# A change to a kernel

A Trainium2 kernel in raw Bass. Each change is traced through the code before it is run; then its result is given, and at the end why.

## The inputs

From the reference program:

~~~python
D_MODEL = 1024
BATCH = 1
SEQ = 512
DEPTH = 2
CTX_LEN = 256
GRID_W = 64
N_MIXERS = 4
MLP_HIDDEN = 4 * D_MODEL
N_MOD = 6
NORM_EPS = 1e-6
NEG_INF = -1e30
ATTN_HEADS = 16
ATTN_KV_HEADS = 4
ATTN_GROUP = ATTN_HEADS // ATTN_KV_HEADS
HEAD_DIM = D_MODEL // ATTN_HEADS
WINDOW = 128
ATTN_BLOCK = 128
ROPE_BASE = 10000.0
ROPE_AXIS_DIM = HEAD_DIM // 2
ROPE_FREQS = ROPE_AXIS_DIM // 2
GLA_HEADS = 4
GLA_KEY_DIM = D_MODEL // 2
GLA_VAL_DIM = D_MODEL
GLA_DK = GLA_KEY_DIM // GLA_HEADS
GLA_DV = GLA_VAL_DIM // GLA_HEADS
GLA_GATE_RANK = 16
GLA_TAU = 16.0
SCAN_CHUNK = 64
RWKV_HEAD_SIZE = 64
RWKV_HEADS = D_MODEL // RWKV_HEAD_SIZE
RWKV_DECAY_RANK = 64
RWKV_AAA_RANK = 64
RWKV_GATE_RANK = 128
RWKV_LN_EPS = 64e-5
L2_EPS = 1e-12
HGRN_EXPAND = 128
HGRN_HEADS = D_MODEL // HGRN_EXPAND
HGRN_FORGET_DIM = HGRN_HEADS * HGRN_EXPAND
HGRN_IN_DIM = D_MODEL // HGRN_HEADS
N_ATTN_LAYERS = (DEPTH + 3) // N_MIXERS
N_GLA_LAYERS = (DEPTH + 2) // N_MIXERS
DEPTH_2 = 1
CHUNK = 64
def setup_inputs(seed=0):
    out = dict(first_inputs(seed))
    for name, value in second_inputs(seed + 1).items():
        if name != "x":
            out[name + "_2"] = value
    return out
def setup_inputs(seed=0):
    import zlib
    import numpy as np
    out = dict(_drawn_inputs(seed))
    spreads = {}
    factors = {'g_post_mix': 3.098,
     'g_pre_mlp': 3.933,
     'g_post_mlp': 3.417,
     'attn_sink': 8.0,
     'gla_g_norm': 5.267,
     'mix_norm_gain_2': 5.508,
     'b_gate_2': 8.0,
     'q_gain_2': 8.0,
     'k_gain_2': 8.0,
     'rel_bias_2': 7.785,
     'ssm_lambda_re_2': 188.592,
     'ssm_lambda_im_2': 10.226,
     'ssm_log_step_2': 3.302,
     'ssm_b_re_2': 23.326,
     'ssm_b_im_2': 21.641,
     'ssm_c_re_2': 23.464,
     'ssm_c_im_2': 23.508,
     'b_glu_2': 36.629,
     'group_bias_2': 64.0,
     'expert_bias_2': 64.0,
     'ffn_norm_gain_2': 8.0}
    for name, (base, spread) in spreads.items():
        noise = np.random.default_rng([zlib.crc32(name.encode()), seed]).standard_normal(out[name].shape)
        drawn = base * np.exp(spread * noise) if base else spread * noise
        out[name] = jnp.asarray(drawn.astype(out[name].dtype))
    for name, factor in factors.items():
        out[name] = (out[name] * factor).astype(out[name].dtype)
    return out
~~~

## The kernel

This version passes the check below. Parts that the changes do not touch are left out, as marked.

~~~python
from contextlib import ExitStack
import concourse.bass as bass
import numpy as np
from concourse import mybir
F32 = mybir.dt.float32
FR = mybir.dt.float32r
I32 = mybir.dt.int32
ALU = mybir.AluOpType
ACT = mybir.ActivationFunctionType
AX = mybir.AxisListType
P = 128
D = 1024
# ... lines 13 to 43 left out
def schedule():
# ... lines 45 to 47 left out
    def dense(name, col, which=0, row=0):
        tiles.append((True, name, which, row, col))
# ... lines 50 to 52 left out
    for t in (8, 9, 0, 1, 2, 3, 4, 5, 6, 7, 10, 11):
        dense("attn_w_qkv", t * P)
        for _ in range(rides_after(t)):
            mod(0, next(rides))
    dense("attn_w_o", 0)
    for t in range(KT):
        if t < KT - 1:
            dense("attn_w_o", (t + 1) * P)
        for _ in range(3 if t < 4 else 2):
            mod(0, next(rides))
    for i in range(MLP_STEPS):
        for t in range(16):
            if t < 8:
                dense("w_mlp_in", (8 * i + t) * P)
            else:
                dense("w_mlp_out", (t - 8) * P, row=i * D)
            if t < 12:
                mod(1, 12 * i + t)
    for h in range(-1, GLA_HEADS):
        if h + 1 < GLA_HEADS:
            dense("gla_w_in", 512 + (h + 1) * P)
            dense("gla_w_in", (h + 1) * P)
        if h >= 0:
            for v in range(2):
                dense("gla_w_in", 2 * D + h * GLA_DV + v * P)
        if h + 1 < GLA_HEADS:
            for v in range(2):
                dense("gla_w_in", D + (h + 1) * GLA_DV + v * P)
    for t in range(KT):
        dense("gla_w_o", t * P)
    for i in range(MLP_STEPS):
        for t in range(KT):
            dense("w_mlp_in", (8 * i + t) * P, 1)
        for t in range(KT):
            dense("w_mlp_out", t * P, 1, i * D)
    for t in range(4):
        dense("w_in_2", 1536 + t * P)
    for half in range(2):
        for t in (2 * half, 2 * half + 1):
            dense("w_in_2", t * P)
            dense("w_in_2", 512 + t * P)
        for t in (2 * half, 2 * half + 1):
            dense("w_in_2", 1024 + t * P)
    for t in range(16):
        dense("w_in_2", 2048 + t * P)
    for t in range(2):
        dense("w_glu_2", 2 * t * P)
    for t in range(KT):
        dense("w_branch_2", t * P)
    for t in range(KT):
        dense("w_out_2", t * P)
    for g in range(EXPERT_GROUPS):
        for e in range(EXPERTS_PER):
            for name in ("w_e_gate_2", "w_e_up_2"):
                for t in range(2):
                    dense(name, t * P, EXPERTS_PER * g + e)
        for t in range(KT):
            dense("w_e_down_2", t * P, 0, g * D)
    return tiles
class At:
    def __init__(self, kinds):
        self.kinds = kinds
        self.u = self.d = self.n = 0
        self.it = None
        self.per = (0, 0, 0)
    def enter(self, it, u, d, n):
        self.it, self.per = it, (u, d, n)
    def leave(self, trips):
        self.u += (trips - 1) * self.per[0]
        self.d += (trips - 1) * self.per[1]
        self.n += (trips - 1) * self.per[2]
        self.it, self.per = None, (0, 0, 0)
    def next_dense(self):
        self.u += 1
        self.d += 1
        self.to_dense()
    def to_dense(self):
        while self.u < len(self.kinds) and not self.kinds[self.u]:
            self.u += 1
    def _times(self, static, per, mod):
        if self.it is None or per == 0:
            return static
        assert per % mod == 0
        return self.it * (per // mod) + static
    def tile(self, add=1):
        return self._times(self.u // RING + add, self.per[0], RING)
    def landed(self):
        if self.it is None:
            return 16 * (self.u // RING + 1)
        return self.it * (16 * (self.per[0] // RING)) + 16 * (self.u // RING + 1)
    def dense(self, add):
        return self._times(self.d + add, self.per[1], 1)
    def group(self, add=1):
        return self._times(self.n + add, self.per[2], 1)
    def bank_uses(self):
        return self._times(self.n // BANKS, self.per[2], BANKS)
def parts_of(tokens):
    return [(0, LAT, 0), (LAT, T, 1)] if tokens == T else [(0, LAT, 0)]
def cuts_of(tokens):
    return [(0, 384), (384, 768)] if tokens == T else [(0, 512)]
# ... lines 153 to 158 stand in the diff
    QUADS = []
    for c in range(CELLS):
        QUADS += [(c, 0), (c, 1)] + [(c - 1, 4), (c - 1, 5)] * (c > 0) + [(c, 2), (c, 3)]
    QUADS += [(CELLS - 1, 4), (CELLS - 1, 5)]
    with ctx:
        sem_cache = {}
        def sem(name):
            if name not in sem_cache:
                sem_cache[name] = ctx.enter_context(nc.semaphore(name))
            return sem_cache[name]
        def sb(stack, name, shape, dt=F32):
            return stack.enter_context(nc.sbuf_tensor(name, shape, dt))
        X = sb(ctx, "X", [P, KT, T])
        with ExitStack() as s0:
            PT = sb(s0, "PT", [P, PT_RING, 512])
            QB = sb(s0, "QB", [P, 2, 4, P], FR)
            SPREAD = sb(s0, "SPREAD", [P, 4, P])
            RC = sb(s0, "RC", [P, 2, 2, P])
            RCT = sb(s0, "RCT", [64, 512])
            RCS = sb(s0, "RCS", [64, 16])
            OU = sb(s0, "OU", [P, 2, 2, P])
        with ExitStack() as s7:
            PAIRS = sb(s7, "PAIRS", [P, KT, T])
        with ExitStack() as s9:
            G = sb(s9, "G", [P, 2, CELLS, KT, P], FR)
            HTOK = sb(s9, "HTOK", [P, 2, LAT // P, D], FR)
            HT = sb(s9, "HT", [P, 2, KT, P], FR)
        with ExitStack() as s10:
            GPLACE = sb(s10, "GPLACE", [P, 2, CELLS, KT, P])
            MW1 = sb(s10, "MW1", [P, 2, 4, TILE], FR)
        HH = sb(ctx, "HH", [P, KT, T], FR)
        HL = sb(ctx, "HL", [P, KT, T], FR)
        with ExitStack() as s8:
            A2F = sb(s8, "A2F", [P, 2, KT, T])
        A2 = sb(ctx, "A2", [P, 2, KT, T], FR)
        AH, AL = A2[:, 0, :, :], A2[:, 1, :, :]
        with ExitStack() as s11:
            MRAW = sb(s11, "MRAW", [P, ERING, TILE])
        RAW = sb(ctx, "RAW", [P, RING, TILE])
        WH = sb(ctx, "WH", [P, WRING, TILE], FR)
        WL = sb(ctx, "WL", [P, WRING, TILE], FR)
        TQ = sb(ctx, "TQ", [P, 2, T])
        TR = sb(ctx, "TR", [P, T])
        VECS = sb(ctx, "VECS", [P, NVEC])
        ROWS = sb(ctx, "ROWS", [P, NROW])
        CONST = sb(ctx, "CONST", [P, 4 * P])
        MOD = sb(ctx, "MOD", [P, 96, 2])
        MODT = sb(ctx, "MODT", [P, 20, 2])
        AMP = sb(ctx, "AMP", [P, 4, KT, 2])
        GATE = sb(ctx, "GATE", [P, 4, KT, 2])
        EPSV = sb(ctx, "EPSV", [P, 1])
        QUARTER = sb(ctx, "QUARTER", [P, 1])
        SSMP = sb(ctx, "SSMP", [P, 13, 16])
        NIL = sb(ctx, "NIL", [P, 1])
        IDENT, ONES, SWAP, HALVES = (CONST[:, i * P:(i + 1) * P] for i in range(4))
        def s6_small():
            return (3 * KT * 20 + 14 * 16 + 64 + 8 + 8 + P + 16 + 16 + 24 + 32 + 8 + 8 + 8 + 32 + 32)
        def vec(name, i=0, n=1):
            at = VEC[name][0] + i
            return VECS[:, at:at + n]
        with ExitStack() as s1:
            KDH = sb(s1, "KDH", [P, KV_HEADS, T], FR)
            KDL = sb(s1, "KDL", [P, KV_HEADS, T], FR)
            VF = sb(s1, "VF", [P, T // P, KV_HEADS, 2 * HD])
            COND = sb(s1, "COND", [P, 2, D])
            MPROD = sb(s1, "MPROD", [P, D])
            COS = sb(s1, "COS", [P, LAT])
            SIN = sb(s1, "SIN", [P, LAT])
            BAND = sb(s1, "BAND", [P, 3 * P])
            BANDF = sb(s1, "BANDF", [P, 2, P], FR)
            IDF = sb(s1, "IDF", [P, P], FR)
            TOP = sb(s1, "TOP", [P, 2, GROUP])
            SHIFT = sb(s1, "SHIFT", [P, 2, GROUP], FR)
            SINKS = sb(s1, "SINKS", [P, GROUP, GROUP])
            PICK = sb(s1, "PICK", [P, P], FR)
            DELTA = sb(s1, "DELTA", [P, 2, GROUP, GROUP])
            NEGSINK = sb(s1, "NEGSINK", [P, KV_HEADS, GROUP])
            SINKD = sb(s1, "SINKD", [P, KV_HEADS, GROUP, GROUP])
            COLS = sb(s1, "COLS", [P, 2])
        with ExitStack() as s3:
# ... lines 239 to 248 left out
            S = sb(s3, "S", [P, 4, GLA_DV])
# ... lines 250 to 393 left out
        hi_done = sem("weight_high")
# ... lines 395 to 425 left out
        def split_high(act, at, nxt):
# ... lines 427 to 432 left out
            nxt.next_dense()
# ... lines 434 to 437 left out
        def split_low(dve, nxt):
            if nxt.u >= NRING:
                return
            w = nxt.d % WRING
            dve.wait_ge(hi_done, nxt.dense(1))
            dve.tensor_tensor(WL[:, w, :], RAW[:, nxt.u % RING, :], WH[:, w, :].bitcast(F32), ALU.subtract
                              ).then_inc(raw_done[nxt.u % RING], 1)
            nxt.next_dense()
# ... lines 446 to 471 left out
        def feature_tiles_by_k(pe, at, xh, xl, cuts, ready, tiles=1, also=None):
            todo = []
            for t in range(tiles):
                at.to_dense()
# ... lines 476 to 508 left out
        def keep_clock(pe, n, out):
            for _ in range(n):
# ... lines 511 to 626 left out
        def after(name, per=1, base=0):
            return lambda e, k: e.wait_ge(sem(name), base + per * (k + 1))
        def Xk(tokens):
            return lambda k: X[:, k, 0:tokens]
        def Yk(tokens):
            return lambda k: Y[:, k, 0:tokens]
        def blocks():
            out, first = [], 0
            for g in range(KV_HEADS):
                for b in (0, 1, 4, 2, 3, 5):
                    near = [kb for kb in (b - 1, b, b + 1) if 0 <= kb < LAT // P] if b < LAT // P else []
                    keys = near + [4, 5]
                    out.append((len(out), g, b, near, keys, first))
                    first += len(keys)
            return out
        WORK = blocks()
        def values_through(n):
            return WORK[n][5] + len(WORK[n][4])
        def queries(g, b):
            return A2[:, :, 2 * g:2 * g + 2, b * P:(b + 1) * P]
        def rope_splits(r):
            return 2 * (r + 1)
        block = ctx.enter_context(nc.Block())
        @block.sync
        def _(sp):
            sp.dma_start(COND[:, :, :], a["cond"]).then_inc(sem("cond_landed"), 16)
            sp.dma_start(VECS[:, :], a["vec"]).then_inc(loads, 16)
            sp.dma_start(CONST[:, :], a["const"]).then_inc(loads, 16)
            sp.dma_start(ROWS[:, :], a["row"]).then_inc(loads, 16)
            for i in range(RING):
                sp.dma_start(RAW[:, i, :], a["stream"][i]).then_inc(raw_full[i], 16)
            for k in range(KT):
                sp.dma_start(X[:, k, :], a["x"][:, k, :]).then_inc(sem(f"x_landed{k // 4}"), 16)
            sp.dma_start(COS[:, :], a["rope"][:, 0:LAT]).then_inc(rope_loads, 16)
            sp.dma_start(SIN[:, :], a["rope"][:, LAT:2 * LAT]).then_inc(rope_loads, 16)
            sp.dma_start(BAND[:, :], a["rope"][:, 2 * LAT:]).then_inc(rope_loads, 16)
            rounds = NRING // RING
            with sp.Fori(1, rounds) as r:
                for i in range(RING):
                    sp.wait_ge(raw_done[i], r)
                    sp.dma_start(RAW[:, i, :], a["stream"][bass.ds(r * RING + i, 1)].rearrange("o p n -> (o p) n")
                                 ).then_inc(raw_full[i], 16)
            for t in range(RING * rounds, NRING):
                sp.wait_ge(raw_done[t % RING], t // RING)
                sp.dma_start(RAW[:, t % RING, :], a["stream"][t]).then_inc(raw_full[t % RING], 16)
            sp.wait_ge(sem("route"), ROUTE_CELLS)
            group_of = [sp.value_load(GROUP_OF[0:1, c:c + 1], min_val=0, max_val=EXPERT_GROUPS - 1) for c in range(CELLS)]
            for i in range(RING):
                sp.wait_ge(raw_done[i], RING_USES[i])
            for i, (c, kind) in enumerate(QUADS):
                for t in range(4):
                    j = 4 * i + t
                    if j == RING:
                        sp.wait_ge(mm_done, DENSE_GROUPS)
                    if j >= ERING:
                        sp.wait_ge(sem("expert_taken"), j - ERING + 1)
                    tile = a["stream"][bass.ds(group_of[c] * GROUP_TILES + (NRING + 4 * kind + t), 1)]
                    sp.dma_start(MRAW[:, j % ERING, :], tile.rearrange("o p n -> (o p) n")).then_inc(expert_landed[j % ERING], 16)
            for k in range(KT):
                sp.wait_ge(sem("quad_read"), len(QUADS) + k + 1)
                sp.dma_start(out_d[:, k, :], X[:, k, 0:LAT]).then_inc(sem("stored"), 16)
            sp.wait_ge(sem("stored"), 16 * KT)
        @block.gpsimd
        def _(pool):
            pool.memset(EPSV[:, :], EPS).then_inc(sem("eps_set"), 1)
            pool.memset(QUARTER[:, :], TWO_PI / 4.0).then_inc(sem("eps_set"), 1)
            pool.memset(VF[:, :, :, HD:2 * HD], 1.0).then_inc(sem("eps_set"), 1)
            norm_wait(pool, "post0", "x", KT)
            for k in range(KT):
                pool.memset(Y[:, k, :], 0.0).then_inc(sem("y_zero"), 1)
            norm_wait(pool, "post2", "x", KT)
            for k in range(KT):
                pool.memset(Y[:, k, 0:LAT], 0.0).then_inc(sem("y_zero"), 1)
            pool.wait_ge(sem("ssm_prep"), SSM_PREP)
            def outputs_scaled(i):
                pool.wait_ge(sem(f"ssm_mats{i % 2}"), 16 * (i // 2 + 1))
                if i:
                    pool.wait_ge(sem("ssm_out"), i)
                for c, f in ((0, 11), (1, 5)):
                    pool.tensor_scalar(TQ[:, 0:2, LAT + c * P:LAT + (c + 1) * P], MATS[:, i % 2, 2:4, :],
                                       PV(f)[:, i:i + 1], None, ALU.mult).then_inc(sem("c_steps"), 1)
                pool.wait_ge(sem("c_steps"), 2 * i + 2)
                pool.tensor_tensor(CM(0), CM(0), CM(3), ALU.add).then_inc(sem("ssm_c"), 1)
# ... lines 710 to 717 stand in the diff
                pool.tensor_scalar(SELT[:, c, :], DROW, SLOT[:, c:c + 1], None, ALU.is_equal).then_inc(sem("slots_picked"), 1)
        @block.tensor
        def _(pe):
            at = At(kinds)
            c768, c512 = cuts_of(T), cuts_of(LAT)
            pe.wait_ge(loads, 16 * NLOADS)
            for k in range(KT):
                norm_sum(pe, "pre0", T, k)
            at.u = 16
            def rotate(r, back):
                if r >= 2:
                    pe.wait_ge(sem("rope_sine"), 2 * (r - 2) + 1)
                wait_read(pe, at, back)
                wait_read(pe, at, back - 1)
                pe.matmul(XP[:, r % 2, :], SWAP, TQ[:, r % 2, 0:LAT], start=True, stop=True).then_inc(sem("rope_swapped"), 1)
            feature_tiles_by_k(pe, at, HH, HL, c768, norm_ready("pre0", T), 2)
            rotate(0, 4)
            for r in range(2, 10):
                at.to_dense()
                feature_tile(pe, at, HH, HL, c768)
                rotate(r - 1, 4)
            rotate(9, 2)
            at.to_dense()
            token_tiles(pe, at, T // P, 2)
            def row_scores(n, g, b, near, c):
                i, (e, j) = 4 * n + c, divmod(c, 2)
                p = i % 2
                if i >= 2:
                    pe.wait_ge(sem("row_max"), i - 1)
                if c == 0 and n:
                    pe.wait_ge(sem("rows_low"), n)
                q = A2[:, e, 2 * g + j, b * P:(b + 1) * P]
                if near:
                    w = P * len(near)
                    pe.matmul(DP[:, 2 * p, 512 - w:512], q, KDH[:, g, near[0] * P:(near[-1] + 1) * P], start=True, stop=False)
                    if b > 0:
                        pe.matmul(DP[:, 2 * p, 512 - w:512 - w + P], IDF[:, :], BANDF[:, 0, :], start=False,
                                  stop=(b == LAT // P - 1))
                    if b < LAT // P - 1:
                        pe.matmul(DP[:, 2 * p, 512 - P:512], IDF[:, :], BANDF[:, 1, :], start=False, stop=True)
                pe.matmul(DP[:, 2 * p + 1, 0:CTX], q, KDH[:, g, LAT:T], start=True, stop=True).then_inc(sem("scored"), 1)
            def turn_rows(n):
                pe.wait_ge(sem("sink_term"), n + 1)
                for c in range(GROUP):
                    last = pe.transpose(DP[:, 1 + c // 2 * 2, 256 + c % 2 * P:384 + c % 2 * P], SPREAD[:, c, :], IDENT)
                last.then_inc(sem("rows_turned"), 1)
            def key_scores(n, g, b, near, kt, s):
                if s >= 2:
                    pe.wait_ge(sem("exponentials"), s - 1)
                out = XP[:, s % 2, :].rearrange("p (e j n) -> p e j n", e=2, j=2)
                keys = slice(kt * P, (kt + 1) * P)
                pe.matmul(out, KDH[:, g, keys], queries(g, b), start=True, stop=False)
                edge = (kt - b) if kt < LAT // P and b < LAT // P else 0
                rows = XP[:, s % 2, :].rearrange("p (c n) -> p c n", c=4)
                last = pe.matmul(rows, KDL[:, g, keys], QB[:, n % 2, :, :], start=False, stop=(edge == 0))
                if edge:
                    last = pe.matmul(rows, BANDF[:, 0 if edge < 0 else 1, :], IDF[:, :].unsqueeze(1).to_broadcast((P, 4, P)),
                                     start=False, stop=True)
                last.then_inc(sem("keyed"), 1)
            def weighted_values(n, g, kt, s, stop):
                pe.wait_ge(sem("exponentials"), s + 1)
                pe.matmul(XP[:, 2 + n % 2, :], VF[:, kt, g, :], PT[:, s % PT_RING, :], start=False, stop=stop).then_inc(sem("attended"), 1)
            for b in range(BANKS):
                wait_read(pe, at, b + 1)
            pe.wait_ge(sem("rope_low"), rope_splits(9))
            pe.wait_ge(sem("band_ready"), 2 + KV_HEADS)
            pe.wait_ge(sem("sink_steps"), 9)
            for n in range(2):
                for c in range(GROUP):
                    row_scores(n, *WORK[n][1:4], c)
                if n == 0:
                    turn_rows(0)
            pe.wait_ge(sem("eps_set"), 3)
            for n, g, b, near, keys, first in WORK:
                pe.wait_ge(sem("rows_low"), n + 1)
                pe.wait_ge(sem("queries_copied"), 2 * n + 2)
                for i, kt in enumerate(keys):
                    key_scores(n, g, b, near, kt, first + i)
                if n + 1 < len(WORK):
                    turn_rows(n + 1)
# ... lines 798 to 806 left out
            for t in range(KT):
                at.to_dense()
# ... lines 809 to 812 left out
            for it in range(MLP_STEPS):
                for t in range(2 * KT):
                    at.to_dense()
# ... lines 816 to 1195 left out
        def _(act):
            at, nxt = At(kinds), At(kinds)
            nxt.to_dense()
# ... lines 1199 to 1738 left out
        def _(dve):
            at, nxt = At(kinds), At(kinds)
            nxt.to_dense()
# ... lines 1742 to 1781 left out
            split_low(dve, nxt)
            split_low(dve, nxt)
# ... lines 1784 to 1805 left out
            def mods(n):
                for _ in range(n):
# ... lines 1808 to 1811 left out
            split_low(dve, nxt)
            groups(2)
            split_low(dve, nxt)
            groups(2)
            dve.wait_ge(rope_loads, 48)
            for r in range(2, 10):
                rope(r - 2)
                rope_low(r - 2)
                if r > 2:
                    split_low(dve, nxt)
# ... lines 1822 to 1825 left out
            split_low(dve, nxt)
# ... lines 1827 to 1886 left out
            split_low(dve, nxt)
            dve.wait_ge(mods_read, 2)
            groups(2)
            for t in range(KT):
                split_low(dve, nxt)
# ... lines 1892 to 1904 left out
            split_low(dve, nxt)
            norm_scale(dve, "pre1", Xk(T), T, amp(1), shift(0, 3))
            for it in range(MLP_STEPS):
# ... lines 1908 to 1913 left out
                for t in range(2 * KT):
                    if it or t not in (0, 2):
                        split_low(dve, nxt)
                    for c in range(2):
                        i = 2 * t + c
                        wait_group(dve, at)
                        if t < KT:
# ... lines 1921 to 1924 left out
                            if it == 0 and i == 1:
                                split_low(dve, nxt)
# ... lines 1927 to 1962 left out
            split_low(dve, nxt)
# ... lines 1964 to 2033 left out
            def forward_slot(h, i):
                more = h + 1 < GLA_HEADS
                if i == 0 and more:
                    gate_logs(h + 1, 0)
                    split_low(dve, nxt)
                if i == 1:
                    if more:
                        split_low(dve, nxt)
# ... lines 2042 to 2046 left out
                if i == 3:
                    split_low(dve, nxt)
                    if more:
                        gate_logs(h + 1, 1)
                if i == 4:
                    split_low(dve, nxt)
                    if h:
                        out_gated(h - 1)
                if i == 5:
# ... lines 2056 to 2058 left out
                    split_low(dve, nxt)
            def backward_slot(h, i):
                if i == 0:
                    gate_weighed(h, 1)
                    split_low(dve, nxt)
# ... lines 2064 to 2131 left out
            for _ in range(2):
                split_low(dve, nxt)
# ... lines 2134 to 2149 left out
            for t in range(KT):
                if t:
                    split_low(dve, nxt)
# ... lines 2153 to 2157 left out
            split_low(dve, nxt)
            norm_scale(dve, "pre3", Xk(LAT), LAT, amp(3), shift(1, 3))
            for it in range(MLP_STEPS):
# ... lines 2161 to 2164 left out
                for t in range(2 * KT):
                    if it or t not in (0, 2):
                        split_low(dve, nxt)
                    wait_group(dve, at)
                    if t < KT:
# ... lines 2170 to 2173 left out
                        if it == 0 and t == 0:
                            split_low(dve, nxt)
# ... lines 2176 to 2189 left out
            split_low(dve, nxt)
# ... lines 2191 to 2210 left out
            for t in range(4):
                if t:
                    split_low(dve, nxt)
# ... lines 2214 to 2234 left out
                dve.reciprocal(st[:, 6:8], st[:, 4:6]).then_inc(sem("denominator2"), 1)
                dve.wait_ge(sem("denominator2"), u + 1)
                dve.tensor_tensor(PB2[:, u % 2, :, 0:w], PB2[:, u % 2, :, 0:w], st[:, 6:8].unsqueeze(2).to_broadcast((P, 2, w)),
                                  ALU.mult).then_inc(sem("probabilities2"), 1)
            def mixed_low2(u):
                p, b = u // 4, u % 4
                dve.wait_ge(sem("mixed_high2"), u + 1)
                dve.tensor_tensor(AL[:, p, b * P:(b + 1) * P], XP[:, 2 + u % 2, 0:P], AH[:, p, b * P:(b + 1) * P].bitcast(F32),
                                  ALU.subtract).then_inc(sem("mixed_low2"), 1)
            for half in range(2):
                for i in range(4):
                    split_low(dve, nxt)
                    groups(1)
                split_low(dve, nxt)
                for i in range(4):
                    dve.wait_ge(sem("head_rstd"), 4 * half + i + 1)
                    wait_read(dve, at, 4 - i)
                    qk = QK2(2 * half + i // 2, i % 2)
                    dve.scalar_tensor_tensor(qk, qk, vec(("q_gain", "k_gain")[i % 2]), RS[:, i, :], ALU.mult, ALU.mult
                                             ).then_inc(sem("head_normed"), 1)
                groups(4)
                at.u, at.d = at.u + 1, at.d + 1
                split_low(dve, nxt)
            maxima2(0)
            for u in range(16):
                if u + 1 < 16:
                    maxima2(u + 1)
                normalise2(u)
                if u >= 2:
                    mixed_low2(u - 2)
            mixed_low2(14)
            mixed_low2(15)
            dve.wait_ge(sem("ssm_trig0"), 2)
            prep(dve.tensor_tensor(PV(8), PV(2), PV(8), ALU.mult))
            prep(dve.tensor_tensor(PV(7), PV(2), PV(7), ALU.mult))
            prep(dve.tensor_scalar(PV(8), PV(8), -1.0, None, ALU.add))
            prep(dve.tensor_tensor(PV(9), lre, lre, ALU.mult))
            prep(dve.tensor_tensor(PV(10), lim, lim, ALU.mult))
            prep(dve.tensor_tensor(PV(9), PV(9), PV(10), ALU.add))
            prep(dve.reciprocal(PV(10), PV(9)))
            prep(dve.tensor_tensor(PV(4), PV(8), lre, ALU.mult))
            prep(dve.tensor_tensor(PV(5), PV(7), lim, ALU.mult))
            prep(dve.tensor_tensor(PV(4), PV(4), PV(5), ALU.add))
            prep(dve.tensor_tensor(PV(11), PV(4), PV(10), ALU.mult))
            prep(dve.tensor_tensor(PV(4), PV(7), lre, ALU.mult))
            prep(dve.tensor_tensor(PV(5), PV(8), lim, ALU.mult))
            prep(dve.tensor_tensor(PV(4), PV(4), PV(5), ALU.subtract))
            prep(dve.tensor_tensor(PV(12), PV(4), PV(10), ALU.mult))
            prep(dve.tensor_scalar(PV(5), PV(12), -1.0, None, ALU.mult))
            assert steps[0] == SSM_PREP
            def ssm_y(t):
                dve.wait_ge(sem("ssm_out"), 4 * (t + 1))
                dve.scalar_tensor_tensor(UT(t), UT(t), vec("ssm_d", t), XP[:, 2 + t % 2, :].rearrange("p (a n) -> p a n", a=2),
                                         ALU.mult, ALU.add).then_inc(sem("ssm_y"), 1)
            def turned(i):
                dve.wait_ge(sem("ssm_driven"), i + 1)
                dve.wait_ge(sem("ssm_trig"), 2 * i + 2)
                if i:
                    dve.wait_ge(sem("ssm_products"), 4 * i)
                sin, cos = TRIG[:, i % 2, 0, :], TRIG[:, i % 2, 1, :]
                for k, (w, q) in enumerate([(0, cos), (1, sin), (1, cos), (0, sin)]):
                    dve.tensor_tensor(PR[:, k, :], XP[:, w, :], q, ALU.mult).then_inc(sem("ssm_turned"), 1)
                dve.wait_ge(sem("ssm_turned"), 4 * i + 4)
                for z, op in ((0, ALU.add), (1, ALU.subtract)):
                    dve.tensor_tensor(TQ[:, z, 0:LAT], PR[:, 2 * z, :], PR[:, 2 * z + 1, :], op).then_inc(sem("ssm_v"), 1)
                dve.wait_ge(sem("ssm_v"), 2 * i + 2)
                for z in range(2):
                    dve.tensor_tensor_scan(TQ[:, z, 0:LAT], PV(2)[:, i:i + 1].to_broadcast((P, LAT)), TQ[:, z, 0:LAT], 0.0,
                                           ALU.mult, ALU.add).then_inc(sem("ssm_z"), 1)
                dve.wait_ge(sem("ssm_z"), 2 * i + 2)
                if i:
                    dve.wait_ge(sem("ssm_out"), i)
                for k, (z, q) in enumerate([(0, cos), (1, sin), (0, sin), (1, cos)]):
                    dve.tensor_tensor(TURNED(k), TQ[:, z, 0:LAT].rearrange("p (a n) -> p a n", a=2),
                                      q.rearrange("p (a n) -> p a n", a=2), ALU.mult).then_inc(sem("ssm_products"), 1)
            def turns(i):
                dve.wait_ge(sem("turn_scaled"), i + 1)
                dve.tensor_scalar(TR[:, 0:LAT], TURN[:, :], MAGIC, MAGIC, ALU.add, ALU.subtract
                                  ).then_inc(sem("turn_steps"), 1)
                dve.wait_ge(sem("turn_steps"), i + 1)
# ... lines 2315 to 2323 stand in the diff
                    ssm_y(i // 4 - 1)
            ssm_y(3)
            for t in range(4):
                dve.wait_ge(sem("ssm_out"), 16)
                pr = PR[:, t, :].rearrange("p (a n) -> p a n", a=2)
                dve.wait_ge(sem("ssm_y"), t + 1)
                dve.tensor_tensor(pr, UT(t), UT(t), ALU.mult).then_inc(sem("gelu_inner"), 1)
                dve.wait_ge(sem("gelu_inner"), 3 * t + 1)
                dve.tensor_scalar(PR[:, t, :], PR[:, t, :], 0.044715, 1.0, ALU.mult, ALU.add).then_inc(sem("gelu_inner"), 1)
                dve.wait_ge(sem("gelu_inner"), 3 * t + 2)
                dve.tensor_tensor(pr, pr, UT(t), ALU.mult).then_inc(sem("gelu_inner"), 1)
            for t in range(4):
                dve.wait_ge(sem("gelu_sigmoid"), t + 1)
                pr = PR[:, t, :].rearrange("p (a n) -> p a n", a=2)
                dve.tensor_tensor(UT(t), UT(t), pr, ALU.mult).then_inc(sem("z_made"), 1)
            for t in range(4):
                dve.wait_ge(sem("z_high"), t + 1)
                dve.tensor_tensor(AL[:, 2 * t:2 * t + 2, LAT:T], UT(t), AH[:, 2 * t:2 * t + 2, LAT:T].bitcast(F32),
                                  ALU.subtract).then_inc(sem("z_low"), 1)
            for t in range(2):
                split_low(dve, nxt)
                for jj in range(2):
                    j = 2 * t + jj
                    wait_read(dve, at, 0)
                    pr = PR[:, j, :].rearrange("p (a n) -> p a n", a=2)
                    dve.tensor_tensor(pr, pr, UT(j), ALU.mult).then_inc(sem("ssm_gated"), 1)
                    at.n += 1
                at.u, at.d = at.u + 1, at.d + 1
            for j in range(4):
                dve.wait_ge(sem("z_high"), 4 + j + 1)
                dve.tensor_tensor(AL[:, 4 + j, 0:LAT], PR[:, j, :], AH[:, 4 + j, 0:LAT].bitcast(F32), ALU.subtract
                                  ).then_inc(sem("z_low"), 1)
            for t in range(KT):
                split_low(dve, nxt)
                if t >= 1:
                    dve.wait_ge(sem("merged_low"), t)
                for half in range(2):
                    wait_group(dve, at)
                    out = TQ[:, t % 2, 0:LAT] if half == 0 else TR[:, 0:LAT]
                    dve.tensor_tensor(out, DP[:, bank(at), :], GATES[:, 8 * half + t, :], ALU.mult
                                      ).then_inc(bank_free[bank(at)], 1)
                    at.n += 1
                at.u, at.d = at.u + 1, at.d + 1
                wait_read(dve, at, 1)
                wait_read(dve, at, 2)
                dve.tensor_tensor(TQ[:, t % 2, 0:LAT], TQ[:, t % 2, 0:LAT], TR[:, 0:LAT], ALU.add).then_inc(sem("merged"), 1)
                dve.wait_ge(sem("merged_high"), t + 1)
                dve.tensor_tensor(HL[:, t, 0:LAT], TQ[:, t % 2, 0:LAT], HH[:, t, 0:LAT].bitcast(F32), ALU.subtract
                                  ).then_inc(sem("merged_low"), 1)
            def add_to_x(t):
                dve.tensor_tensor(X[:, t, 0:LAT], DP[:, bank(at), :], X[:, t, 0:LAT], ALU.add
                                  ).then_inc(bank_free[bank(at)], 1)
            for t in range(KT):
                split_low(dve, nxt)
                wait_group(dve, at)
                add_to_x(t)
                at.n, at.u, at.d = at.n + 1, at.u + 1, at.d + 1
                if t >= 2:
                    norm_add(dve, "ffn", LAT, t - 1)
            norm_add(dve, "ffn", LAT, KT - 1)
            dve.wait_ge(sem("router_split"), 1)
            dve.tensor_tensor(RWL[:, :], RW[:, :], RWH[:, :].bitcast(F32), ALU.subtract).then_inc(sem("router_split"), 1)
            steps = [0]
            def route(ins):
                ins.then_inc(sem("route"), 1)
                steps[0] += 1
                dve.wait_ge(sem("route"), steps[0])
            route(dve.scalar_tensor_tensor(TRI[:, :], IOTA[:, 0:P], 1.0, IDENT, ALU.mult, ALU.mult, accum_out=PIDX[:, 0:1]))
            route(dve.tensor_scalar(TRI[:, :], IOTA[:, 0:P], PIDX[:, 0:1], None, ALU.is_gt))
            route(dve.tensor_scalar(SLOT[:, 0:4], IOTA[:, 0:LAT:P], PIDX[:, 0:1], None, ALU.add))
            route(dve.tensor_scalar(SLOT[:, 4:8], SLOT[:, 0:4], float(LAT), None, ALU.add))
            norm_scale(dve, "ffn", Xk(LAT), LAT, lambda k, s: vec("ffn_gain", k), nil)
            def r4(i):
                return RT[:, i, 0:16].rearrange("p (m g) -> p m g", g=4)
            def r1(i):
                return RT[:, i, 0:4].unsqueeze(2)
            def over4(i):
                return RT[:, i, 0:4].unsqueeze(2).to_broadcast((P, 4, 4))
            pref = PREF[:, :].unsqueeze(1).to_broadcast((P, 4, 4))
            def first_of(src, top, out):
# ... lines 2404 to 2521 left out
def kernel(**inputs):
# ... lines 2523 to 2525 left out
    w = {
        "w_mod": x["w_mod"], "attn_w_qkv": x["attn_w_qkv"], "attn_w_o": x["attn_w_o"], "w_mlp_in": x["w_mlp_in"],
        "w_mlp_out": x["w_mlp_out"], "gla_w_in": x["gla_w_in"], "gla_w_o": x["gla_w_o"], "w_in_2": x["w_in_2"],
# ... lines 2529 to 2531 left out
    tiles = schedule()
    stream = np.zeros((len(tiles), P, TILE), np.float32)
    for i, (_, name, which, row, col) in enumerate(tiles):
# ... lines 2535 to 2537 left out
        elif name == "w_mod":
            stream[i] = w[name][which, :, col:col + P].T
        else:
            stream[i] = w[name][which, row:row + D, col:col + P].reshape(KT, P, P).transpose(1, 0, 2).reshape(P, TILE)
# ... lines 2542 to 2603 left out
~~~

## The check

Each version is built for the chip and then run in the instruction-level simulator with its race detector on. The run must end, and the outputs must be finite and agree with the reference within bounds. A version can fail by a data race, a semaphore race, a deadlock, NaN or inf, wrong values, a read of memory that it has not written, or a refusal by the build. The simulator fills memory that was never written with NaN and refuses most reads of bytes that still belong to an earlier tile. The race detector takes semaphore waits and drains, with what follows from them, as order. Queue order serves between TensorE's matmuls and transposes, except in the row-tile case below; on another engine it does not order a compute instruction's write after an earlier compute instruction's read, whatever the distance. It also counts as data races, when nothing orders them, two engines on one PSUM bank and 32-partition quadrant, reads included; two matmuls from different row tiles of one tiling mode into one bank and quadrant; and two Pool instructions in which different Q7 cores both read or both write the same 16 partitions, the cores being counted from each operand's start partition. A wait on an engine's compute instruction covers its earlier compute instructions. Most reads of SBUF or PSUM bytes last written under another tensor's name are refused, padding included.

## Change 1, to the kernel above

~~~diff
--- before.py
+++ after.py
@@ -153,6 +153,7 @@
 def backbone_kernel(nc, a, out_d):
     ctx = ExitStack()
     kinds = [t[0] for t in schedule()]
+    STAGES = [(name, which) for dense, name, which, _, _ in schedule() if dense]
     NRING = len(kinds) - EXPERT_GROUPS * GROUP_TILES
     RING_USES = [len(range(i, NRING, RING)) for i in range(RING)]
     DENSE_SPLITS = sum(kinds[:NRING])
@@ -710,8 +711,14 @@
                 pool.tensor_tensor(CM(2), CM(1), CM(2), ALU.subtract).then_inc(sem("ssm_c"), 1)
                 pool.wait_ge(sem("ssm_c"), 3 * i + 1)
                 pool.tensor_scalar(CM(3), CM(0), -1.0, None, ALU.mult).then_inc(sem("ssm_c"), 1)
+            nxt = At(kinds)
+            nxt.to_dense()
+            while nxt.d < STAGES.index(("w_in_2", 0)) + 17:
+                nxt.next_dense()
             for i in range(16):
                 outputs_scaled(i)
+                if i < 15:
+                    split_low(pool, nxt)
             pool.wait_ge(sem("route_exp"), 3)
             pool.wait_ge(sem("router_made"), 5)
             for c in range(CELLS):
@@ -2315,9 +2322,11 @@
                 dve.tensor_tensor(TURN[:, :], TURN[:, :], TR[:, 0:LAT], ALU.subtract).then_inc(sem("ssm_turns"), 1)
             turns(0)
             for i in range(16):
-                split_low(dve, nxt)
                 if i < 15:
+                    nxt.next_dense()
                     turns(i + 1)
+                else:
+                    split_low(dve, nxt)
                 turned(i)
                 groups(1)
                 if i % 4 == 0 and i:
~~~

### Trace

1. By hunk:
 - Hunk 1 adds `STAGES`, a host list of `(name, which)` for the dense tiles.
 - Hunk 2 gives Pool its own `At` cursor, moved to `STAGES.index(("w_in_2", 0)) + 17`, and calls `split_low(pool, nxt)` after `outputs_scaled(i)` for i = 0..14. It touches `WL`, `RAW`, `WH`, `hi_done` and `raw_done[*]`.
 - Hunk 3 makes DVE only advance `nxt` for i = 0..14, and split at i = 15 after no `turns`.

2. Hunk 1: the tuples are `(True, name, which, row, col)`, and `kernel` unpacks five fields too. The "w_in_2" entries use which = 0, so `index` finds the first. The comprehension's `dense` stays local. Closed.

3. Is 17 where DVE's cursor stands? Let W be the first w_in_2 tile. The stage has 4 + 2·6 + 16 = 32 tiles, so the gate tiles are W+16..W+31. Suppose DVE enters gla_w_o with two tiles of it split. It makes 7 splits there for 8 tiles, so one tile ahead. Then come 1 before `pre3`, 14 + 1 in the first MLP trip and 16 in each later one: still one ahead. Then 1 + 3 + 2·6 = 16 splits give W+17. The GLA count rests on left-out lines, so check from the other end: from W+17 there are 16 + 2 + 8 + 8 = 34 calls, against 15 + 2 + 8 + 8 = 33 tiles left. The last call meets `if nxt.u >= NRING: return`. From W+16 the counts would be equal and DVE would never need that guard. Both ends favour 17.

4. Which tiles does each engine take? Trip 0: Pool W+17. Trip 7: Pool W+24. Trip 14: Pool W+31. Trip 15: DVE W+32, the first w_glu tile. DVE's 15 `next_dense` calls take it from W+17 to W+32. No tile is skipped or doubled. Only dense tiles follow here, so u and d advance together, and Pool's u comes from the same `to_dense`.

5. Is the instruction legal on Pool? `WL`, `RAW` and `WH` are all SBUF, full 128 partitions, and Pool already issues `tensor_tensor` with `ALU.add`. The Trainium skill's GPSIMD page bars PSUM; none is used. The same Q7 core handles the same partitions in each Pool instruction.

6. Can Pool's write of `WL[:, w, :]` overtake the matmul reading the slot's old tile? `split_low` itself waits only `hi_done >= nxt.dense(1)`. The slot's `WH` is rewritten by the activation engine before that increment, and `WH` and `WL` of one tile share the index and are read by the same group. The wait protecting `WH` would carry over to `WL`; it lies in left-out lines of `split_high`. The landed DMA reaches the reader through the same `hi_done`.

7. Can the two producers race on `raw_done[i]`? Tile u's increment precedes SP's reload of the slot, since SP waits `raw_done[t % RING], t // RING`. The reload precedes the high split of tile u + RING, which precedes its `hi_done` and low split. Thus DVE's and Pool's increments of one counter are chained, at the hand-over W+16/W+17 and at W+31/W+32 as well.

8. Does Pool's place in line make a cycle? The split of W+17+i now follows `outputs_scaled(i)`, which waits `ssm_out >= i`; DVE's old split followed `turned(i-1)`, which waits only `ssm_out >= i-1`. So the new order is stricter by one trip. PE's trip i consumes W+16+i, split by Pool after `outputs_scaled(i-1)`, which needs `ssm_out >= i-1`, i.e. outputs 0..i-2. A PE order with the gate tile before output i-1 still runs; only one before output i-2 would lock. The printed DVE order `turned(i)`, then `groups(1)`, with `turned(i)` needing output i-1, fits a skew of at most one. PE's loop is left out.

9. Does PE lose an order it got from DVE's splits? `ssm_turned` and `ssm_products` increments remain on DVE. Whether PE waits on them before refilling `XP` is in left-out lines; reuse of `XP[:, w, :]` after `turned` has its own counter to wait on. At i = 15 the omitted `turns(16)` was never there.

10. Weighing: cursor, tile coverage and semaphore chain agree. The riskiest new access is Pool's write of `WL`, closed by `dve.wait_ge(hi_done, nxt.dense(1))`, which in the shared function becomes Pool's wait. The remaining risk is a cycle through PE's unseen order. A pass is the forecast.

Verdict before the run: it passes the check (chance of passing: 77 in 100).

### Result

The version passed the check. It also gave the right result on a Trainium2 chip.

## Why change 1 passed

A near version failed with a data race:

~~~text
RaceCondition: Single-core race (core 0)
READ(RAW) without proper synchronization with prior op WRITE(RAW) that updates weight_landed1 to 1184, but this READ only waited on weight_landed1 >= 1168. The prior op is SDMA packets on HWDGE queue of SP (qSPDynamicHW) engines 0,1,2,3,4,5,6,7,8,9,10,11,12,13,14,15 (#308 on engine 0).
Prior Instruction I-91 :  SP DMACopy out=[dt.float32@RAW_set+1024:[[4096, 128], [1, 1024]], R64[SP_bcreg0_lo:SP_bcreg0_hi]] in=[dt.float32@in_stream_set:R[SP_tmp_89][[1024, 128], [1, 1024]], R64[SP_bcreg0_lo:SP_bcreg0_hi]] queue=qSPDynamicHW mode=Copy oob_is_err=True cce_op=AluOpType.bypass single_packet=False ant_dge_precooked=True  update:S[weight_landed1]+=16
[cut]
~~~

From that version to this one:

~~~diff
--- before.py
+++ after.py
@@ -714,5 +714,5 @@
             nxt = At(kinds)
             nxt.to_dense()
-            while nxt.d < STAGES.index(("w_in_2", 0)) + 13:
+            while nxt.d < STAGES.index(("w_in_2", 0)) + 17:
                 nxt.next_dense()
             for i in range(16):
~~~

The change could most easily have broken where Pool's new cursor starts. It must begin at the dense tile that DVE's cursor has reached, because `split_low` does two things: it reads `RAW[:, nxt.u % RING, :]`, and it increments `raw_done`, which lets SP reload that slot.

Let W be the first w_in_2 tile. By step 3's count, which takes DVE's position at gla_w_o as given and checks it against the calls that remain, DVE has split through W+16 when the scan loop begins. `while nxt.d < STAGES.index(("w_in_2", 0)) + 17:` gives Pool W+17 to W+31, and DVE's 15 `nxt.next_dense()` calls carry it to W+32. Each tile is split once, so its slot is released only after its one low split.

With `+ 13`, Pool would take W+13 to W+27. DVE had already split and released W+13 to W+16, so SP may reload those slots while Pool reads them. The message fits: the read had waited for `weight_landed1 >= 1168`, and the conflicting DMA raises it to 1184, one load of 16 later in the same slot. The message names the SP DMACopy but not the reader, which is likely Pool's `split_low`. In that version W+28 to W+31 would also get no low split; the run stopped before showing any effect of that.

The deciding rule is the code's slot hand-back through `raw_done`; the message shows its breach.

The trace in hindsight. The forecast was right. Steps 3 and 4 decided it: 17 splits of w_in_2 are done before the loop, 34 calls meet 33 remaining tiles, and W+17 to W+31 go to Pool. 

Step 3 assumed DVE's position at gla_w_o, then checked it from the far end. Steps 6, 8 and 9 rested on left-out lines of `split_high` and of PE's loop. The pass settles in the simulator the doubts about `WL` reuse, a cycle through PE and refilling `XP`; the chip run gave the right result too. Step 7 treated the increments of `raw_done` but did not spell out that a cursor set too low would read a slot already handed back.

To carry over. When some iterations of a ring consumer move to another engine with its own cursor, count the first engine's consumed tiles up to the hand-over and require the new cursor to start exactly there, since a tile taken again may sit in a slot already released for reload.
